# A change to a kernel

A Trainium2 kernel in Tile. Each change is traced through the code before it is run; then its result is given, and at the end why.

## The inputs

From the reference program:

~~~python
D_MODEL = 1024
BATCH = 1
SEQ = 1024
DEPTH = 1
MEM_LEN = 256
RET_HEADS = 8
RET_DK = 64
RET_DV = 64
RET_CHUNK = 128
RET_WIDTH = RET_HEADS * RET_DV
RET_THETA_BASE = 10000.0
DIFF_HEADS = 4
DIFF_DQK = 64
DIFF_DV = 2 * DIFF_DQK
DIFF_WIDTH = DIFF_HEADS * DIFF_DV
Q_BLOCK = 128
MIX_WIDTH = RET_WIDTH + DIFF_WIDTH
RET_QK_COLS = RET_HEADS * RET_DK
DIFF_QK_COLS = DIFF_HEADS * 2 * DIFF_DQK
IN_SIZES = (RET_QK_COLS, RET_QK_COLS, RET_WIDTH, RET_WIDTH, DIFF_QK_COLS, DIFF_QK_COLS, DIFF_WIDTH)
IN_COLS = 2 * RET_QK_COLS + 2 * RET_WIDTH + 2 * DIFF_QK_COLS + DIFF_WIDTH
XATTN_HEADS = 4
XATTN_DH = D_MODEL // XATTN_HEADS
FFN_HIDDEN = -(-(8 * D_MODEL) // (3 * 256)) * 256
EPS = 1e-6
kernel_name = "hymba_retention_diffattn_memxattn_swiglu"
_drawn_inputs = setup_inputs
def setup_inputs(seed: int = 0) -> dict:
    key = jax.random.key(seed)
    ks = jax.random.split(key, 24)
    f32 = jnp.float32
    def w(k, shape, fan_in):
        return jax.random.normal(k, shape, f32) * (fan_in ** -0.5)
    def gain(k, shape):
        return 1.0 + 0.02 * jax.random.normal(k, shape, f32)
    L = DEPTH
    return {
        "x": jax.random.normal(ks[0], (BATCH, SEQ, D_MODEL), f32),
        "mem": jax.random.normal(ks[1], (BATCH, MEM_LEN, D_MODEL), f32),
        "norm_mix": gain(ks[2], (L, D_MODEL)),
        "w_in": w(ks[3], (L, D_MODEL, IN_COLS), D_MODEL),
        "diff_q_gain": gain(ks[4], (L, DIFF_DQK)),
        "diff_k_gain": gain(ks[5], (L, DIFF_DQK)),
        "diff_lambda": 0.1 * jax.random.normal(ks[6], (L, 4, DIFF_DQK), f32),
        "diff_subln": gain(ks[7], (L, DIFF_DV)),
        "group_scale": gain(ks[8], (L, MIX_WIDTH)),
        "w_out": w(ks[9], (L, MIX_WIDTH, D_MODEL), MIX_WIDTH),
        "norm_x": gain(ks[10], (L, D_MODEL)),
        "norm_mem": gain(ks[11], (L, D_MODEL)),
        "xq": w(ks[12], (L, D_MODEL, D_MODEL), D_MODEL),
        "xkv": w(ks[13], (L, D_MODEL, 2 * D_MODEL), D_MODEL),
        "xq_gain": gain(ks[14], (L, XATTN_DH)),
        "xk_gain": gain(ks[15], (L, XATTN_DH)),
        "xo": w(ks[16], (L, D_MODEL, D_MODEL), D_MODEL),
        "norm_ffn": gain(ks[17], (L, D_MODEL)),
        "w_gate": w(ks[18], (L, D_MODEL, FFN_HIDDEN), D_MODEL),
        "w_up": w(ks[19], (L, D_MODEL, FFN_HIDDEN), D_MODEL),
        "w_down": w(ks[20], (L, FFN_HIDDEN, D_MODEL), FFN_HIDDEN),
    }
def setup_inputs(seed=0):
    import zlib
    import numpy as np
    out = dict(_drawn_inputs(seed))
    spreads = {}
    factors = {'diff_q_gain': 6.183,
     'diff_k_gain': 5.316,
     'diff_subln': 5.216,
     'group_scale': 4.805,
     'norm_x': 8.0,
     'norm_mem': 8.0,
     'xq_gain': 8.0,
     'xk_gain': 8.0,
     'norm_ffn': 13.698}
    for name, (base, spread) in spreads.items():
        noise = np.random.default_rng([zlib.crc32(name.encode()), seed]).standard_normal(out[name].shape)
        drawn = base * np.exp(spread * noise) if base else spread * noise
        out[name] = __import__('jax').numpy.asarray(drawn.astype(out[name].dtype))
    for name, factor in factors.items():
        out[name] = (out[name] * factor).astype(out[name].dtype)
    return out
~~~

## The kernel

This version passes the check below. Parts that the changes do not touch are left out, as marked.

~~~python
from contextlib import ExitStack
import numpy as np
import concourse.bacc as bacc
import concourse.bass as bass
import concourse.tile as tile
from concourse import bass_utils, mybir
F32 = mybir.dt.float32
F32R = mybir.dt.float32r
I32 = mybir.dt.int32
AF = mybir.ActivationFunctionType
ALU = mybir.AluOpType
AX = mybir.AxisListType
P = 128
S = 1024
D = 1024
NT = 8
KB = 8
M = 256
HID = 2816
NH = HID // P
EPS = 1e-6
MAGIC = 0x5F3759DF
FFN_CHUNKS = [4, 4, 4, 4, 4, 2]
G_MIX, G_MEM, G_GS, G_SUB, G_DQ, G_DK, G_XQ, G_XK = 0, 8, 16, 24, 25, 26, 27, 29
NG = 31
U_RET, U_DIF, U_OUT, U_KV, U_XQ, U_XO, U_GU, U_DN = 0, 16, 28, 36, 52, 60, 68, 112
NU = 134
NW, NST, NT4, NH1, NH5, LEAD = 11, 3, 6, 12, 8, 4
TC = {}
def body(ctx, tc, a, out):
    nc = tc.nc
    ve, sc, gp, sp = nc.vector, nc.scalar, nc.gpsimd, nc.sync
    class pe:
        @staticmethod
        def matmul(*args, **kw):
            return tc.keep_in_program_order(nc.tensor.matmul(*args, **kw))
        @staticmethod
        def transpose(*args, **kw):
            return tc.keep_in_program_order(nc.tensor.transpose(*args, **kw))
    cp = ctx.enter_context(tc.tile_pool(name="const", bufs=1))
    big = ctx.enter_context(tc.tile_pool(name="big", bufs=2))
    stp = ctx.enter_context(tc.tile_pool(name="stp", bufs=NST))
    up = ctx.enter_context(tc.tile_pool(name="up", bufs=NW))
    kvp = ctx.enter_context(tc.tile_pool(name="kvp", bufs=2))
    tp4 = ctx.enter_context(tc.tile_pool(name="tp4", bufs=NT4))
    sm = ctx.enter_context(tc.tile_pool(name="sm", bufs=2))
    drp = ctx.enter_context(tc.tile_pool(name="drp", bufs=1, space=bass.MemoryType.DRAM))
    ps_mm = ctx.enter_context(tc.tile_pool(name="ps_mm", bufs=2, space=bass.MemoryType.PSUM))
    ps_s = ctx.enter_context(tc.tile_pool(name="ps_s", bufs=2, space=bass.MemoryType.PSUM))
    ps_ms = ctx.enter_context(tc.tile_pool(name="ps_ms", bufs=2, space=bass.MemoryType.PSUM))
    def t4(name, dt=F32):
        return tp4.tile([P, 1024], dt, tag="t4", name=name)
    def kv8(name, dt=F32):
        return kvp.tile([P, 2, 1024], dt, tag="kv", name=name)
    def mm(name):
        return ps_mm.tile([P, 512], F32, tag="mm", name=name)
    def ms(name):
        return ps_ms.tile([P, 512], F32, tag="ms", name=name)
    def s2(name):
        return ps_s.tile([P, 1024], F32, tag="S", name=name)
    def small(n, tag, name):
        return sm.tile([P, n], F32, tag=tag, name=name)
    def bc(ap, n):
        return ap.unsqueeze(2).broadcast_to([ap.shape[0], ap.shape[1], n])
    def low(eng, dst, src, hi):
        eng.tensor_tensor(out=dst, in0=src, in1=hi.bitcast(F32), op=ALU.subtract)
    def raw(name):
        return stp.tile([P, 1024], F32, tag="st", name=name)
    def unit(i, name, eng=None, pool=None, heng=None, stage=raw):
        st = stage(f"st_{name}")
        sp.dma_start(st, a["w"][i])
        hi, lo = ((pool or up).tile([P, 1024], F32R, tag="w", name=f"u{x}_{name}") for x in "hl")
        if heng is None:
            sc.copy(hi, st)
        else:
            heng.tensor_copy(hi, st)
        low(eng or gp, lo, st, hi)
        return hi, lo
    def mm3(ps, pairs, start=True, stop=True):
        n = len(pairs)
        for i, ((lh, ll), (rh, rl)) in enumerate(pairs):
            pe.matmul(ps, lh, rh, start=start and i == 0, stop=False)
            pe.matmul(ps, lh, rl, start=False, stop=False)
            pe.matmul(ps, ll, rh, start=False, stop=stop and i == n - 1)
    def mmf(ps, pairs):
        n = len(pairs)
        for i, (l, r) in enumerate(pairs):
            pe.matmul(ps, l, r, start=i == 0, stop=i == n - 1)
    def rsqrt(ss, n, mean, name):
        xh = small(32, "rs_x", f"rx_{name}")[:, :n]
        y = small(32, "rs_y", f"ry_{name}")[:, :n]
        w = small(32, "rs_w", f"rw_{name}")[:, :n]
        ve.tensor_scalar(out=ss, in0=ss, scalar1=mean, scalar2=EPS, op0=ALU.mult, op1=ALU.add)
        ve.tensor_scalar(out=xh, in0=ss, scalar1=-0.5, scalar2=None, op0=ALU.mult)
        ve.tensor_scalar(out=y.bitcast(I32), in0=ss.bitcast(I32), scalar1=1, scalar2=None,
                         op0=ALU.logical_shift_right)
        ve.tensor_scalar(out=y.bitcast(I32), in0=y.bitcast(I32), scalar1=-1, scalar2=MAGIC,
                         op0=ALU.mult, op1=ALU.add)
        for it in range(3):
            ve.tensor_tensor(out=w, in0=y, in1=y, op=ALU.mult)
            ve.tensor_tensor(out=w, in0=w, in1=xh, op=ALU.mult)
            dst = ss if it == 2 else y
            ve.scalar_tensor_tensor(out=dst, in0=w, scalar=1.5, in1=y, op0=ALU.add, op1=ALU.mult)
    def halves(name):
        return [big.tile([P, KB, 2, 512], F32R, tag="A", name=f"{name}{h}") for h in range(2)]
    def tok(hv, k, t):
        ap = hv[t // 4]
        o = (t % 4) * P
        return ap[:, k, 0, o:o + P], ap[:, k, 1, o:o + P]
    p1 = ExitStack()
    c1 = p1.enter_context(tc.tile_pool(name="c1", bufs=1))
    h1p = p1.enter_context(tc.tile_pool(name="h1p", bufs=NH1))
    h5p = p1.enter_context(tc.tile_pool(name="h5p", bufs=NH5))
    uqp = p1.enter_context(tc.tile_pool(name="uqp", bufs=2))
    t4p = p1.enter_context(tc.tile_pool(name="t4p", bufs=3))
    def h1(name, dt=F32):
        return h1p.tile([P, 256], dt, tag="h1", name=name)
    def t4b(name):
        return t4p.tile([P, 1024], F32, tag="t4b", name=name)
    def h5(name):
        return h5p.tile([P, P], F32, tag="h5", name=name)
    def const(pool, name, shape, eng=gp):
        t = pool.tile(list(shape), F32, tag=name, name=name)
        eng.dma_start(t, a[name])
        return t
    gains = const(cp, "gains", (P, NG), eng=sc)
    xT = halves("xT")
    order = [("d", 0), ("r", 0), ("d", 1), ("r", 1), ("d", 2), ("r", 2), ("d", 3), ("r", 3)]
    def load_group(kind, g):
        if kind == "r":
            return [unit(U_RET + 4 * g + i, f"r{g}_{i}") for i in range(4)]
        return [unit(U_DIF + 3 * g + i, f"d{g}_{i}", pool=uqp if i == 0 else up) for i in range(3)]
    def load_xT(q, j):
        st = raw(f"xs{q}_{j}")
        s3 = st.rearrange("p (k t) -> p k t", k=4)
        sp.dma_start(s3, a["xT"][:, 4 * j:4 * j + 4, 256 * q:256 * q + 256])
        hv, o = xT[q // 2], 256 * (q % 2)
        for i in range(4):
            k = 4 * j + i
            g = gains[:, G_MIX + k:G_MIX + k + 1]
            sc.activation(hv[:, k, 0, o:o + 256], s3[:, i], AF.Copy, scale=g)
            ve.scalar_tensor_tensor(out=hv[:, k, 1, o:o + 256], in0=s3[:, i], scalar=g,
                                    in1=hv[:, k, 0, o:o + 256].bitcast(F32), op0=ALU.mult, op1=ALU.subtract)
    rstd = cp.tile([P, NT], F32, tag="rstd", name="rstd")
    rstd2 = cp.tile([P, NT], F32, tag="rstd2", name="rstd2")
    def token_norm(q):
        for t in (2 * q, 2 * q + 1):
            xt = t4(f"x_{t}")
            sp.dma_start(xt, a["x"][t])
            sc.activation(xt, xt, AF.Square, accum_out=rstd[:, t:t + 1])
        sl = rstd[:, 2 * q:2 * q + 2]
        with tc.high_priority():
            rsqrt(sl, 2, 1.0 / D, f"x{q}")
        ve.tensor_tensor(out=rstd2[:, 2 * q:2 * q + 2], in0=sl, in1=sl, op=ALU.mult)
        for t in (2 * q, 2 * q + 1):
            gp.tensor_scalar(out=tab[:, t], in0=tab[:, t], scalar1=rstd[:, t:t + 1], scalar2=None, op0=ALU.mult)
    w0 = [unit(U_DIF, "d0_0", eng=ve, pool=uqp)]
    load_xT(0, 0)
    load_xT(0, 1)
    w0 += [unit(U_DIF + i, f"d0_{i}", eng=(ve, gp)[i - 1], heng=ve, stage=t4) for i in (1, 2)]
    ones = const(cp, "ones", (P, 3))
    ident = const(cp, "ident", (P, P))
    tab = const(c1, "tab", (P, NT, 2, 32))
    causal = const(c1, "causal", (P, P))
    zeta = const(c1, "zeta", (P, 8))
    token_norm(0)
    for q in range(1, 4):
        load_xT(q, 0)
        load_xT(q, 1)
        token_norm(q)
    lam_t = t4("lam_t")
    lamv = lam_t[:, 0:256].rearrange("p (a d) -> p a d", a=4)
    gp.dma_start(lamv, a["lamv"])
    lp = lam_t[:, 256:384].rearrange("p (a d) -> p a d", a=2)
    lsum = small(2, "lsum", "lsum")
    neglam = cp.tile([P, 1], F32, tag="neglam", name="neglam")
    ve.tensor_tensor(out=lp, in0=lamv[:, 0::2, :], in1=lamv[:, 1::2, :], op=ALU.mult)
    ve.tensor_reduce(out=lsum, in_=lp, axis=AX.X, op=ALU.add)
    sc.activation(lsum, lsum, AF.Exp)
    ve.tensor_tensor(out=neglam, in0=lsum[:, 1:2], in1=lsum[:, 0:1], op=ALU.subtract)
    ve.tensor_scalar(out=neglam, in0=neglam, scalar1=-0.2, scalar2=None, op0=ALU.add)
    gx = cp.tile([P, 11], F32, tag="gx", name="gx")
    ve.tensor_scalar(out=gx[:, 0:4], in0=gains[:, G_GS:G_GS + 4], scalar1=0.5, scalar2=None, op0=ALU.mult)
    ve.tensor_scalar(out=gx[:, 4:8], in0=gains[:, G_GS + 4:G_GS + 8], scalar1=gains[:, G_SUB:G_SUB + 1],
                     scalar2=0.8, op0=ALU.mult, op1=ALU.mult)
    ve.tensor_scalar(out=gx[:, 8:9], in0=gains[:, G_DK:G_DK + 1], scalar1=0.125, scalar2=None, op0=ALU.mult)
    ve.tensor_scalar(out=gx[:, 9:11], in0=gains[:, G_XK:G_XK + 2], scalar1=1.0 / 16, scalar2=None, op0=ALU.mult)
    ve.tensor_tensor(out=gx[:, 9:11], in0=gx[:, 9:11], in1=gains[:, G_XQ:G_XQ + 2], op=ALU.mult)
    Rs = []
    for i in range(2):
        r = c1.tile([P, P], F32, tag=f"R{i}", name=f"R{i}")
        gp.memset(r, 0.0)
        Rs.append(r)
    mix_d = drp.tile([KB, P, S], F32, tag="mix", name="mix_d")
# ... lines 195 to 213 left out
    pend2, pend3 = [], []
    def cols(u, k, n, o=0, w=None):
        kk = 1024 // n
        b = n * (k % kk) + o
        w = n if w is None else w
        hi, lo = u[k // kk]
        return hi[:, b:b + w], lo[:, b:b + w]
    class Ret:
        def __init__(self, g, w):
            self.g, self.w = g, w
            self.msk = c1.tile([P, 2, P], F32, tag="msk", bufs=2, name=f"msk{g}")
            gp.dma_start(self.msk, a["msk"][:, g])
            self.xi = c1.tile([P, P], F32, tag="xi", bufs=2, name=f"xi{g}")
            gp.dma_start(self.xi, a["xi"][:, g])
            self.o, self.rg = t4b(f"ro{g}"), t4b(f"rg{g}")
            self.st = {}
        def gemm(self, t, i):
            if i == 0:
                self.ps = mm(f"g_r{self.g}_{t}")
            g, ps = self.g, self.ps
            mm3(ps, [(tok(xT, k, t), cols(self.w, k, 512)) for k in (2 * i, 2 * i + 1)], start=i == 0, stop=i == 3)
            if i < 3:
                return
            A, B, qk, v = (h1(f"r{x}{g}_{t}") for x in "ABqv")
            v = v[:, 0:P]
            self.st[t] = qk, v
            r32 = lambda ap: ap.rearrange("p (a b) -> p a b", b=32)
            src = r32(ps[:, 0:256])
            cosb = tab[:, t, 0:1, :].broadcast_to([P, 8, 32])
            sinb = tab[:, t, 1:2, :].broadcast_to([P, 8, 32])
            A, B, dst = r32(A), r32(B), r32(qk)
            ve.tensor_tensor(out=A, in0=src, in1=cosb, op=ALU.mult)
            ve.tensor_tensor(out=B, in0=src, in1=sinb, op=ALU.mult)
            gp.tensor_tensor(out=dst[:, 0::2, :], in0=A[:, 0::2, :], in1=B[:, 1::2, :], op=ALU.subtract)
            gp.tensor_tensor(out=dst[:, 1::2, :], in0=A[:, 1::2, :], in1=B[:, 0::2, :], op=ALU.add)
            sc.activation(v, ps[:, 256:384], AF.Copy, scale=rstd[:, t:t + 1])
            sc.activation(self.rg[:, t * P:t * P + P], ps[:, 384:512], AF.Copy, scale=rstd[:, t:t + 1])
        def e1(self, n):
            pass
        e3 = e1
        def m1(self, n):
            qk, v = self.st[n]
            nm = f"{self.g}_{n}"
# ... lines 257 to 310 left out
            def f0(last):
                sqs.append(t4(f"rsq{g}"))
                sc.activation(sqs[0], o, AF.Square)
                ve.tensor_reduce(out=ss, in_=p64(sqs[0]), axis=AX.X, op=ALU.add)
            def f1(last):
                sc.activation(sqs[0], rg, AF.Tanh, scale=0.5)
                rsqrt(ss, 16, 1.0 / 64, f"r{g}")
            def f2(last):
                ve.scalar_tensor_tensor(out=rg, in0=sqs[0], scalar=1.0, in1=rg, op0=ALU.add, op1=ALU.mult)
                gp.tensor_tensor(out=rg, in0=rg, in1=o, op=ALU.mult)
            def f3(last):
                ve.tensor_tensor(out=p64(o), in0=p64(rg), in1=bc(ss, 64), op=ALU.mult)
            fins.extend([f0, f1, f2, f3] + to_mix(o, g, gx[:, g:g + 1]))
    class Diff:
        def __init__(self, g, w):
            self.g, self.w = g, w
            self.kT = kv8(f"dkT{g}", F32R)
            self.kv = kvp.tile([P, NT, 2 * P], F32, tag="kv", name=f"dkv{g}")
            self.o = t4b(f"do{g}")
            self.q, self.ks, self.ss = {}, {}, {}
        def qgemm(self, p, i):
# ... lines 332 to 347 left out
            self.q[p] = qh, ql, sq
        def kvgemm(self, t, k0, k1):
            if k0 == 0:
                self.ps = mm(f"kv{self.g}_{t}")
            mm3(self.ps[:, 0:256], [(tok(xT, k, t), cols(self.w[1:], k, 256)) for k in range(k0, k1)],
                start=k0 == 0, stop=k1 == KB)
        def gemm(self, t, i):
            if t % 2 == 0:
                if i < 2:
                    self.qgemm(t // 2, i)
                    return
                k0, k1 = 4 * (i - 2), 4 * (i - 1)
            else:
                k0, k1 = 2 * i, 2 * i + 2
            self.kvgemm(t, k0, k1)
            if i == 3:
                sc.activation(self.kv[:, t, :], self.ps[:, 0:256], AF.Copy, scale=rstd[:, t:t + 1])
                self.ks[t] = self.kv[:, t, 0:P]
        def e1(self, t):
            g = self.g
            nm = f"{g}_{t}"
            kn = self.ks[t]
            sp_ = ms(f"dss{nm}")
            pe.matmul(sp_[:, 0:2], self.q[t // 2][2][:, (t % 2) * P:(t % 2) * P + P], ones[:, 0:2],
                      start=True, stop=True)
            ss = sm.tile([P, 4], F32, tag="dss", bufs=6, name=f"dsm{nm}")
            self.ss[t] = ss
            sk = h5(f"dks{nm}")
            sc.activation(sk, kn, AF.Square)
            p64 = lambda ap: ap.rearrange("p (a d) -> p a d", d=64)
            ve.tensor_reduce(out=ss[:, 0:2], in_=p64(sk), axis=AX.X, op=ALU.add)
            ve.tensor_scalar(out=ss[:, 2:4], in0=sp_[:, 0:2], scalar1=rstd2[:, t:t + 1], scalar2=None, op0=ALU.mult)
            rsqrt(ss, 4, 1.0 / 64, f"d{nm}")
            ve.tensor_tensor(out=p64(kn), in0=p64(kn), in1=bc(ss[:, 0:2], 64), op=ALU.mult)
            ve.tensor_scalar(out=ss[:, 2:4], in0=ss[:, 2:4], scalar1=rstd[:, t:t + 1], scalar2=None, op0=ALU.mult)
        def e3(self, t):
            tp = ms(f"dkt{self.g}_{t}")
            pe.transpose(tp[:, 0:P], self.ks.pop(t), ident)
            dst = slice(P * t, P * t + P)
            gk = gx[:, 8:9]
            sc.activation(self.kT[:, 0, dst], tp[:, 0:P], AF.Copy, scale=gk)
            ve.scalar_tensor_tensor(out=self.kT[:, 1, dst], in0=tp[:, 0:P], scalar=gk,
                                    in1=self.kT[:, 0, dst].bitcast(F32), op0=ALU.mult, op1=ALU.subtract)
        def m1(self, i):
# ... lines 392 to 397 left out
            nmx, Z, rz, cf = (sm.tile([P, 2], F32, tag=x, bufs=3, name=f"{x}{nm}") for x in ("nmx", "Z", "rz", "cf"))
# ... lines 399 to 443 left out
            def f0(last):
                sq = t4(f"dosq{g}")
                sc.activation(sq, o, AF.Square)
                ve.tensor_reduce(out=ss, in_=sq.rearrange("p (a d) -> p a d", d=P), axis=AX.X, op=ALU.add)
            def f1(last):
                rsqrt(ss, 8, 1.0 / P, f"do{g}")
            def f2(last):
                o3 = o.rearrange("p (a d) -> p a d", d=P)
                ve.tensor_tensor(out=o3, in0=o3, in1=bc(ss, P), op=ALU.mult)
            fins.extend([f0, f1, f2] + to_mix(o, 4 + g, gx[:, 4 + g:5 + g]))
    class Mem:
        def __init__(self):
# ... lines 456 to 466 left out
            self.rm = cp.tile([P, 2], F32, tag="rm", name="rm")
# ... lines 468 to 476 left out
        def load(self, c):
            if c < 8:
                self.u[c] = [unit(U_KV + 2 * c + i, f"kv{c}_{i}", eng=ve if i else gp) for i in range(2)]
        def gemm(self, c, i):
            t, h = divmod(i, 2)
            if i == 0:
                self.load(c + 2)
            if h == 0:
                self.ps = mm(f"xkv_{c}_{t}")
            ps = self.ps
            b = lambda k: slice(256 * (k % 4) + t * P, 256 * (k % 4) + t * P + P)
            mm3(ps[:, 0:256], [((self.h[k // 4][:, b(k)], self.l[k // 4][:, b(k)]), cols(self.u[c], k, 256))
                               for k in range(4 * h, 4 * h + 4)], start=h == 0, stop=h == 1)
            if h == 0:
                return
            dst = (self.kn if c < 4 else self.vx)[:, t, 256 * (c % 4):256 * (c % 4) + 256]
            sc.activation(dst, ps[:, 0:256], AF.Copy, scale=self.rm[:, t:t + 1])
            if c < 4:
                sq = h1(f"ksq{c}_{t}")
                sc.activation(sq, dst, AF.Square, accum_out=self.ssk[:, 4 * t + c:4 * t + c + 1])
            if t == 0:
                return
            load_mix(c)
            if c == 3:
                rsqrt(self.ssk, 8, 1.0 / 256, "kx")
                for j in range(2):
                    k3 = self.kn[:, j].rearrange("p (h d) -> p h d", d=256)
                    ve.tensor_tensor(out=k3, in0=k3, in1=bc(self.ssk[:, 4 * j:4 * j + 4], 256), op=ALU.mult)
    fins, late2, late3 = [], [], []
    objs, ws = {}, {0: w0}
    mem = None
    def item(n):
        if n >= 64:
            return mem, n - 64
        gi = n // NT
        if gi not in objs:
            kind, g = order[gi]
            objs[gi] = (Ret if kind == "r" else Diff)(g, ws[gi])
            if gi + 1 < len(order):
                ws[gi + 1] = load_group(*order[gi + 1])
        return objs[gi], n % NT
    def call(name, n):
        if 0 <= n < 64:
            o, t = item(n)
            getattr(o, name)(t)
    def gemm(n, parts=range(4)):
        for i in parts:
            o, t = item(n)
            o.gemm(t, i)
    kord = [g + (4 if kind == "d" else 0) for kind, g in order]
    def load_mix(i):
        if i >= len(kord) - 1:
            return
        kb = kord[i]
        st = raw(f"mixs{kb}")
        sp.dma_start(st, mix_d[kb])
        for h in range(2):
            sl = slice(512 * h, 512 * h + 512)
            sc.copy(mixT[h][:, kb, 0, :], st[:, sl])
            low(ve, mixT[h][:, kb, 1, :], st[:, sl], mixT[h][:, kb, 0, :])
    def run_fin(last=False):
        if fins:
            fins.pop(0)(last)
    def drain(lst):
        todo = list(lst)
        lst.clear()
        for f in todo:
            f()
    for n in range(LEAD):
        gemm(n, (0, 1))
        if n == LEAD - 1:
            call("e1", n - 3)
            gemm(n, (2,))
            call("e1", n - 2)
            gemm(n, (3,))
            call("e1", n - 1)
        else:
            gemm(n, (2, 3))
    for n in range(64):
        if n + LEAD == 64:
            mixT[:] = halves("mix")
        if n == 60:
            mem = Mem()
            mem.load(0)
            mem.load(1)
        pend2[:], pend3[:] = late2, late3
        late2.clear()
        late3.clear()
        if n:
            call("m1", n)
            gemm(n + LEAD, (0,))
            call("e1", n + LEAD - 1)
            gemm(n + LEAD, (1,))
            call("e3", n + LEAD - 2)
            drain(pend2)
        else:
            gemm(LEAD, (0, 1))
            call("e3", 0)
            call("e1", LEAD - 1)
            call("e3", 1)
            call("m1", 0)
            call("e3", 2)
        gemm(n + LEAD, (2,))
        run_fin()
        gemm(n + LEAD, (3,))
        drain(pend3)
    while len(fins) > 2:
        run_fin(True)
    for n in range(64 + LEAD, 72):
        gemm(n)
        if n > 64 + LEAD:
            run_fin(True)
    kn, vx = mem.kn, mem.vx
    p1.close()
    bp = ctx.enter_context(tc.tile_pool(name="bp", bufs=1))
    xr = bp.tile([P, NT, D], F32, tag="B", name="xr")
    xnp = ctx.enter_context(tc.tile_pool(name="xnp", bufs=2))
    def add_res(t, c, ps):
        sl = xr[:, t, 512 * c:512 * c + 512]
        ve.tensor_tensor(out=sl, in0=ps, in1=sl, op=ALU.add)
    def normed(dst, t, grow, name):
        sq = t4(f"sq_{name}")
        r = small(1, "rn", f"r_{name}")
        sc.activation(sq, xr[:, t, :], AF.Square, accum_out=r)
        rsqrt(r, 1, 1.0 / D, name)
        xn = xnp.tile([P, 1024], F32, tag="xn", name=f"xn_{name}")
        ve.scalar_tensor_tensor(out=xn, in0=xr[:, t, :], scalar=r, in1=grow, op0=ALU.mult, op1=ALU.mult)
        def fin():
            pt = s2(f"tr_{name}")
            for k in range(KB):
                pe.transpose(pt[:, k * P:k * P + P], xn[:, k * P:k * P + P], ident)
            hv, o = dst[t // 4], (t % 4) * P
            p3 = pt.rearrange("p (k t) -> p k t", t=P)
            sc.copy(hv[:, :, 0, o:o + P], p3)
            low(ve, hv[:, :, 1, o:o + P], p3, hv[:, :, 0, o:o + P])
        return fin
    def gain_row(name):
        g = t4(name)
        sp.dma_start(g, a[name])
        return g
    grow = gain_row("g_x")
    hT = [None, None]
    mend = []
    def put(dst, name, t):
        if t % 4 == 0:
            dst[t // 4] = big.tile([P, KB, 2, 512], F32R, tag="A", name=f"{name}{t // 4}")
    for c in range(2):
        u = [unit(U_OUT + 4 * c + i, f"wo{c}_{i}", eng=ve if i % 2 else gp) for i in range(4)]
        for t in range(NT):
            ps = mm(f"wo_{c}_{t}")
            mm3(ps, [(tok(mixT, k, t), cols(u, k, 512)) for k in kord])
            xt = t4(f"xres_{c}_{t}")[:, 0:512]
            sp.dma_start(xt, a["x"][t][:, 512 * c:512 * c + 512])
            ve.tensor_tensor(out=xr[:, t, 512 * c:512 * c + 512], in0=ps, in1=xt, op=ALU.add)
            if len(mend) == 2:
                mend.pop(0)()
            if c == 1:
                put(hT, "hT", t)
                mend.append(normed(hT, t, grow, f"x{t}"))
    h3 = [None, None]
    hd = {}
    def head(h):
        uq = [unit(U_XQ + 2 * h + i, f"xq{h}_{i}") for i in range(2)]
        uo = [unit(U_XO + 2 * h + i, f"xo{h}_{i}") for i in range(2)]
        vh = tp4.tile([P, 2, 2, 256], F32R, tag="t4", name=f"xv{h}")
        vsl = vx[:, :, 256 * h:256 * h + 256]
        sc.copy(vh[:, :, 0, :], vsl)
        low(gp, vh[:, :, 1, :], vsl, vh[:, :, 0, :])
        hd[h] = [uq, uo, vh, None]
    def head_k(h):
        kT = tp4.tile([P, 2, 2, 256], F32R, tag="t4", name=f"xkT{h}")
        tp = ms(f"xkt{h}")
        for i in range(2):
            for t in range(2):
                pe.transpose(tp[:, i * 256 + t * P:i * 256 + t * P + P],
                             kn[:, t, 256 * h + i * P:256 * h + i * P + P], ident)
        for i in range(2):
            gk = gx[:, 9 + i:10 + i]
            sc.activation(kT[:, i, 0, :], tp[:, i * 256:i * 256 + 256], AF.Copy, scale=gk)
            ve.scalar_tensor_tensor(out=kT[:, i, 1, :], in0=tp[:, i * 256:i * 256 + 256], scalar=gk,
                                    in1=kT[:, i, 0, :].bitcast(F32), op0=ALU.mult, op1=ALU.subtract)
        hd[h][3] = kT
    def two(ap):
        return ap.rearrange("p (i t) -> p i t", i=2)
    def part2(name, src):
        t = tp4.tile([P, 2, 2, 256], F32R, tag="t4", name=name)
        sc.copy(t[:, :, 0, :], src)
        low(ve, t[:, :, 1, :], src, t[:, :, 0, :])
        return t
    st = {}
    def xG(n):
        h, p = divmod(n, 4)
        if p == 0:
            head(h)
        uq = hd[h][0]
        hv, o = hT[p // 2], 256 * (p % 2)
        ps = mm(f"xq{n}")
        for i in range(2):
            mm3(ps[:, 256 * i:256 * i + 256],
                [(cols(uq, k, 256, i * P, P), (hv[:, k, 0, o:o + 256], hv[:, k, 1, o:o + 256])) for k in range(KB)])
        sq = t4(f"xsq{n}")[:, 0:512]
        qT = part2(f"xqT{n}", two(ps))
        sc.activation(sq, ps, AF.Square)
        ve.tensor_tensor(out=sq[:, 0:256], in0=sq[:, 0:256], in1=sq[:, 256:512], op=ALU.add)
        st[n] = [qT, sq]
    def xS(n):
        h, p = divmod(n, 4)
        qT, sq = st[n]
        kT = hd[h][3]
        sp_ = ms(f"xss{n}")
        for e in range(2):
            pe.matmul(sp_[:, e:e + 1], sq[:, e * P:e * P + P], ones[:, 2:3], start=True, stop=True)
        rq = small(2, "rq", f"rq{n}")
        ve.tensor_copy(rq, sp_[:, 0:2])
        rsqrt(rq, 2, 1.0 / 256, f"q{n}")
        s = s2(f"xs{n}")
        for e in range(2):
            mm3(s[:, 256 * e:256 * e + 256],
                [((qT[:, i, 0, e * P:e * P + P], qT[:, i, 1, e * P:e * P + P]), (kT[:, i, 0, :], kT[:, i, 1, :]))
                 for i in range(2)])
        nmx, Z = small(2, "xnm", f"xm{n}"), small(2, "xZ", f"xZ{n}")
        ve.tensor_reduce(out=nmx, in_=two(s[:, 0:512]), axis=AX.X, op=ALU.max, negate=True)
        ve.tensor_tensor(out=nmx, in0=nmx, in1=rq, op=ALU.mult)
        pr = t4(f"xp{n}")[:, 0:512]
        for e in range(2):
            sc.activation(pr[:, 256 * e:256 * e + 256], s[:, 256 * e:256 * e + 256], AF.Exp,
                          bias=nmx[:, e:e + 1], scale=rq[:, e:e + 1], accum_out=Z[:, e:e + 1])
        ve.reciprocal(Z, Z)
        ve.tensor_tensor(out=two(pr), in0=two(pr), in1=bc(Z, 256), op=ALU.mult)
        st[n] = pr
    def xT_(n):
        pr = st[n]
        tp = ms(f"xpt{n}")
        for mt in range(2):
            for e in range(2):
                pe.transpose(tp[:, 256 * mt + e * P:256 * mt + e * P + P],
                             pr[:, 256 * e + mt * P:256 * e + mt * P + P], ident)
        st[n] = part2(f"xpT{n}", two(tp))
    def xO(n):
        pT, vh = st[n], hd[n // 4][2]
        ot = ms(f"xot{n}")
        for i in range(2):
            mm3(ot[:, 256 * i:256 * i + 256],
                [((vh[:, mt, 0, i * P:i * P + P], vh[:, mt, 1, i * P:i * P + P]), (pT[:, mt, 0, :], pT[:, mt, 1, :]))
                 for mt in range(2)])
        st[n] = part2(f"xoT{n}", two(ot))
    def xX(n, parts=range(4)):
        h, p = divmod(n, 4)
        oT, uo = st[n], hd[h][1]
        for e, c in [divmod(i, 2) for i in parts]:
            t = 2 * p + e
            ps = mm(f"xo{n}_{e}_{c}")
            mm3(ps, [((oT[:, i, 0, e * P:e * P + P], oT[:, i, 1, e * P:e * P + P]),
                      cols(uo[i:i + 1], 0, 1024, 512 * c, 512)) for i in range(2)])
            add_res(t, c, ps)
            if h == 3 and c == 1:
                put(h3, "h3T", t)
                mend.append(normed(h3, t, hd["g"], f"f{t}"))
    xG(0)
    mend.pop(0)()
    head_k(0)
    for n in range(15):
        old = list(mend)
        mend.clear()
        xS(n)
        xG(n + 1)
        if n == 11:
            hd["g"] = gain_row("g_ffn")
        xT_(n)
        drain(old)
        if n > 0:
            xX(n - 1)
        if n % 4 == 3:
            head_k(n // 4 + 1)
        xO(n)
    xS(15)
    old = list(mend)
    mend.clear()
    xX(14)
    xT_(15)
    drain(old)
    xO(15)
    j0 = 0
    for ci, cn in enumerate(FFN_CHUNKS):
        gts, ugs = [None] * cn, {}
        def gate_up(jj, h, mid=None):
            j = j0 + jj
            if h == 0:
                ugs[jj] = [unit(U_GU + 2 * j + i, f"gu{j}_{i}") for i in range(2)]
                if jj < 2:
                    kvt = kv8(f"gT{j}", F32R)
                    gts[jj] = (kvt[:, 0], kvt[:, 1])
                else:
                    gts[jj] = (t4(f"gTh{j}", F32R), t4(f"gTl{j}", F32R))
            ug, gt = ugs[jj], gts[jj]
            ps = s2(f"gu{j}_{h}")
            for i in range(2):
                if i and mid is not None:
                    mid()
                mm3(ps[:, 512 * i:512 * i + 512],
                    [(cols(ug[i:i + 1], k, P), (h3[h][:, k, 0, :], h3[h][:, k, 1, :])) for k in range(KB)])
            sl = t4(f"sl{j}_{h}")[:, 0:512]
            hs = slice(512 * h, 512 * h + 512)
            sc.activation(sl, ps[:, 0:512], AF.Silu)
            ve.tensor_tensor(out=sl, in0=ps[:, 512:1024], in1=sl, op=ALU.mult)
            sc.copy(gt[0][:, hs], sl)
            low(gp, gt[1][:, hs], sl, gt[0][:, hs])
        if ci == 0:
            gate_up(0, 0)
            xX(15)
            mend.pop(0)()
            mend.pop(0)()
            gate_up(1, 0, lambda: drain(mend))
            gate_up(0, 1)
            gate_up(1, 1)
        for jj in range(0 if ci else 2, cn):
            gate_up(jj, 0)
            gate_up(jj, 1)
        wd = [unit(U_DN + j0 + i, f"dn{j0 + i}") for i in range(cn)]
# ... lines 796 to 834 left out
    def units(m):
        n = m.shape[1]
        kk = 1024 // n
        return m.reshape(KB // kk, kk, P, n).transpose(0, 2, 1, 3).reshape(KB // kk, P, 1024)
# ... lines 839 to 843 left out
        u.append(units(np.concatenate([cut(2560, 128, g), cut(3072, 128, g)], axis=1)))
# ... lines 845 to 865 left out
def build(arrays):
    nc = bacc.Bacc("TRN2", target_bir_lowering=False, num_devices=1)
    aps = {k: nc.dram_tensor(f"in_{k}_dram", v.shape, mybir.dt.from_np(v.dtype), kind="ExternalInput").ap()
           for k, v in arrays.items()}
    out = nc.dram_tensor("out_0_dram", (NT, P, D), F32, kind="ExternalOutput").ap()
    with tile.TileContext(nc, **TC) as tc:
        with ExitStack() as ctx:
            body(ctx, tc, aps, out)
    return nc
# ... lines 875 to 883 left out
~~~

## The check

Each version is built for the chip and then run in the instruction-level simulator with its race detector on. The run must end, and the outputs must be finite and agree with the reference within bounds. A version can fail by a data race, a semaphore race, a deadlock, NaN or inf, wrong values, a read of memory that it has not written, or a refusal by the build. The simulator fills memory that was never written with NaN and refuses most reads of bytes that still belong to an earlier tile. Tile gives a tile its slot at its first write; tiles of one tag take their slots in the order in which the code first writes them, while other ready work may be reordered; a deadlock over slots is found when the kernel is built. The race detector takes semaphore waits and drains, with what follows from them, as order. Queue order serves between TensorE's matmuls and transposes, except in the row-tile case below; on another engine it does not order a compute instruction's write after an earlier compute instruction's read, whatever the distance. It also counts as data races, when nothing orders them, two engines on one PSUM bank and 32-partition quadrant, reads included; two matmuls from different row tiles of one tiling mode into one bank and quadrant; and two Pool instructions in which different Q7 cores both read or both write the same 16 partitions, the cores being counted from each operand's start partition. A wait on an engine's compute instruction covers its earlier compute instructions. Most reads of SBUF or PSUM bytes last written under another tensor's name are refused, padding included.

## Change 1, to the kernel above

~~~diff
--- before.py
+++ after.py
@@ -27,6 +27,9 @@
 NU = 134
 NW, NST, NT4, NH1, NH5, LEAD = 11, 3, 6, 12, 8, 4
 TC = {}
+PIN = True
+AT_R = (0, 2, 3, 5)
+AT_D = (0, 2, 3)
 def body(ctx, tc, a, out):
     nc = tc.nc
     ve, sc, gp, sp = nc.vector, nc.scalar, nc.gpsimd, nc.sync
@@ -66,12 +69,14 @@
         eng.tensor_tensor(out=dst, in0=src, in1=hi.bitcast(F32), op=ALU.subtract)
     def raw(name):
         return stp.tile([P, 1024], F32, tag="st", name=name)
-    def unit(i, name, eng=None, pool=None, heng=None, stage=raw):
+    def unit(i, name, eng=None, pool=None, heng=None, stage=raw, pin=False):
         st = stage(f"st_{name}")
         sp.dma_start(st, a["w"][i])
         hi, lo = ((pool or up).tile([P, 1024], F32R, tag="w", name=f"u{x}_{name}") for x in "hl")
         if heng is None:
-            sc.copy(hi, st)
+            c = sc.copy(hi, st)
+            if pin:
+                tc.keep_in_program_order(c)
         else:
             heng.tensor_copy(hi, st)
         low(eng or gp, lo, st, hi)
@@ -90,15 +95,18 @@
         xh = small(32, "rs_x", f"rx_{name}")[:, :n]
         y = small(32, "rs_y", f"ry_{name}")[:, :n]
         w = small(32, "rs_w", f"rw_{name}")[:, :n]
+        ve.tensor_scalar(out=xh, in0=ss, scalar1=-0.5 * mean, scalar2=-0.5 * EPS, op0=ALU.mult, op1=ALU.add)
         ve.tensor_scalar(out=ss, in0=ss, scalar1=mean, scalar2=EPS, op0=ALU.mult, op1=ALU.add)
-        ve.tensor_scalar(out=xh, in0=ss, scalar1=-0.5, scalar2=None, op0=ALU.mult)
         ve.tensor_scalar(out=y.bitcast(I32), in0=ss.bitcast(I32), scalar1=1, scalar2=None,
                          op0=ALU.logical_shift_right)
         ve.tensor_scalar(out=y.bitcast(I32), in0=y.bitcast(I32), scalar1=-1, scalar2=MAGIC,
                          op0=ALU.mult, op1=ALU.add)
         for it in range(3):
-            ve.tensor_tensor(out=w, in0=y, in1=y, op=ALU.mult)
-            ve.tensor_tensor(out=w, in0=w, in1=xh, op=ALU.mult)
+            if n == 1:
+                ve.scalar_tensor_tensor(out=w, in0=y, scalar=xh, in1=y, op0=ALU.mult, op1=ALU.mult)
+            else:
+                ve.tensor_tensor(out=w, in0=y, in1=y, op=ALU.mult)
+                ve.tensor_tensor(out=w, in0=w, in1=xh, op=ALU.mult)
             dst = ss if it == 2 else y
             ve.scalar_tensor_tensor(out=dst, in0=w, scalar=1.5, in1=y, op0=ALU.add, op1=ALU.mult)
     def halves(name):
@@ -124,20 +132,36 @@
         eng.dma_start(t, a[name])
         return t
     gains = const(cp, "gains", (P, NG), eng=sc)
+    lam_t = c1.tile([P, 384], F32, tag="lam", name="lam_t")
+    lamv = lam_t[:, 0:256].rearrange("p (a d) -> p a d", a=4)
+    sc.dma_start(lamv, a["lamv"])
     xT = halves("xT")
     order = [("d", 0), ("r", 0), ("d", 1), ("r", 1), ("d", 2), ("r", 2), ("d", 3), ("r", 3)]
-    def load_group(kind, g):
+    def load_part(kind, g, i):
         if kind == "r":
-            return [unit(U_RET + 4 * g + i, f"r{g}_{i}") for i in range(4)]
-        return [unit(U_DIF + 3 * g + i, f"d{g}_{i}", pool=uqp if i == 0 else up) for i in range(3)]
-    def load_xT(q, j):
-        st = raw(f"xs{q}_{j}")
-        s3 = st.rearrange("p (k t) -> p k t", k=4)
-        sp.dma_start(s3, a["xT"][:, 4 * j:4 * j + 4, 256 * q:256 * q + 256])
+            return unit(U_RET + 4 * g + i, f"r{g}_{i}", eng=gp, pin=PIN)
+        return unit(U_DIF + 3 * g + i, f"d{g}_{i}", pool=uqp if i == 0 else up, pin=PIN)
+    xst, xnt = {}, {}
+    def load_x(q, stages, first=True):
+        for j in range(2):
+            st = stages[j](f"xs{q}_{j}")
+            xst[q, j] = st.rearrange("p (k t) -> p k t", k=4)
+            sp.dma_start(xst[q, j], a["xT"][:, 4 * j:4 * j + 4, 256 * q:256 * q + 256])
+        for t in (2 * q, 2 * q + 1):
+            xnt[t] = stages[2 + t % 2](f"x_{t}")
+            sp.dma_start(xnt[t], a["x"][t])
+    def split_x(q, j):
+        s3 = xst.pop((q, j))
         hv, o = xT[q // 2], 256 * (q % 2)
-        for i in range(4):
+        gs = [gains[:, G_MIX + k:G_MIX + k + 1] for k in range(4 * j, 4 * j + 4)]
+        if q and j in (0, 1):
+            gp.tensor_tensor(out=s3, in0=s3, in1=bc(gains[:, G_MIX + 4 * j:G_MIX + 4 * j + 4], 256), op=ALU.mult)
+            hi, lo = (hv[:, 4 * j:4 * j + 4, x, o:o + 256] for x in range(2))
+            sc.copy(hi, s3)
+            low(ve, lo, s3, hi)
+            return
+        for i, g in enumerate(gs):
             k = 4 * j + i
-            g = gains[:, G_MIX + k:G_MIX + k + 1]
             sc.activation(hv[:, k, 0, o:o + 256], s3[:, i], AF.Copy, scale=g)
             ve.scalar_tensor_tensor(out=hv[:, k, 1, o:o + 256], in0=s3[:, i], scalar=g,
                                     in1=hv[:, k, 0, o:o + 256].bitcast(F32), op0=ALU.mult, op1=ALU.subtract)
@@ -145,8 +169,7 @@
     rstd2 = cp.tile([P, NT], F32, tag="rstd2", name="rstd2")
     def token_norm(q):
         for t in (2 * q, 2 * q + 1):
-            xt = t4(f"x_{t}")
-            sp.dma_start(xt, a["x"][t])
+            xt = xnt.pop(t)
             sc.activation(xt, xt, AF.Square, accum_out=rstd[:, t:t + 1])
         sl = rstd[:, 2 * q:2 * q + 2]
         with tc.high_priority():
@@ -155,30 +178,24 @@
         for t in (2 * q, 2 * q + 1):
             gp.tensor_scalar(out=tab[:, t], in0=tab[:, t], scalar1=rstd[:, t:t + 1], scalar2=None, op0=ALU.mult)
     w0 = [unit(U_DIF, "d0_0", eng=ve, pool=uqp)]
-    load_xT(0, 0)
-    load_xT(0, 1)
+    for j in range(2):
+        st = raw(f"xs0_{j}")
+        xst[0, j] = st.rearrange("p (k t) -> p k t", k=4)
+        sp.dma_start(xst[0, j], a["xT"][:, 4 * j:4 * j + 4, 0:256])
+        split_x(0, j)
     w0 += [unit(U_DIF + i, f"d0_{i}", eng=(ve, gp)[i - 1], heng=ve, stage=t4) for i in (1, 2)]
     ones = const(cp, "ones", (P, 3))
     ident = const(cp, "ident", (P, P))
     tab = const(c1, "tab", (P, NT, 2, 32))
     causal = const(c1, "causal", (P, P))
     zeta = const(c1, "zeta", (P, 8))
-    token_norm(0)
-    for q in range(1, 4):
-        load_xT(q, 0)
-        load_xT(q, 1)
-        token_norm(q)
-    lam_t = t4("lam_t")
-    lamv = lam_t[:, 0:256].rearrange("p (a d) -> p a d", a=4)
-    gp.dma_start(lamv, a["lamv"])
-    lp = lam_t[:, 256:384].rearrange("p (a d) -> p a d", a=2)
-    lsum = small(2, "lsum", "lsum")
-    neglam = cp.tile([P, 1], F32, tag="neglam", name="neglam")
-    ve.tensor_tensor(out=lp, in0=lamv[:, 0::2, :], in1=lamv[:, 1::2, :], op=ALU.mult)
-    ve.tensor_reduce(out=lsum, in_=lp, axis=AX.X, op=ALU.add)
-    sc.activation(lsum, lsum, AF.Exp)
-    ve.tensor_tensor(out=neglam, in0=lsum[:, 1:2], in1=lsum[:, 0:1], op=ALU.subtract)
-    ve.tensor_scalar(out=neglam, in0=neglam, scalar1=-0.2, scalar2=None, op0=ALU.add)
+    for j in range(2):
+        st = t4(f"xs1_{j}")
+        xst[1, j] = st.rearrange("p (k t) -> p k t", k=4)
+        sp.dma_start(xst[1, j], a["xT"][:, 4 * j:4 * j + 4, 256:512])
+    for t in range(4):
+        xnt[t] = (t4 if t < 2 else raw)(f"x_{t}")
+        sp.dma_start(xnt[t], a["x"][t])
     gx = cp.tile([P, 11], F32, tag="gx", name="gx")
     ve.tensor_scalar(out=gx[:, 0:4], in0=gains[:, G_GS:G_GS + 4], scalar1=0.5, scalar2=None, op0=ALU.mult)
     ve.tensor_scalar(out=gx[:, 4:8], in0=gains[:, G_GS + 4:G_GS + 8], scalar1=gains[:, G_SUB:G_SUB + 1],
@@ -361,7 +378,7 @@
                 k0, k1 = 2 * i, 2 * i + 2
             self.kvgemm(t, k0, k1)
             if i == 3:
-                sc.activation(self.kv[:, t, :], self.ps[:, 0:256], AF.Copy, scale=rstd[:, t:t + 1])
+                sc.copy(self.kv[:, t, :], self.ps[:, 0:256])
                 self.ks[t] = self.kv[:, t, 0:P]
         def e1(self, t):
             g = self.g
@@ -376,10 +393,13 @@
             sc.activation(sk, kn, AF.Square)
             p64 = lambda ap: ap.rearrange("p (a d) -> p a d", d=64)
             ve.tensor_reduce(out=ss[:, 0:2], in_=p64(sk), axis=AX.X, op=ALU.add)
-            ve.tensor_scalar(out=ss[:, 2:4], in0=sp_[:, 0:2], scalar1=rstd2[:, t:t + 1], scalar2=None, op0=ALU.mult)
+            ve.tensor_copy(ss[:, 2:4], sp_[:, 0:2])
+            ve.tensor_scalar(out=ss, in0=ss, scalar1=rstd2[:, t:t + 1], scalar2=None, op0=ALU.mult)
             rsqrt(ss, 4, 1.0 / 64, f"d{nm}")
+            ve.tensor_scalar(out=ss, in0=ss, scalar1=rstd[:, t:t + 1], scalar2=None, op0=ALU.mult)
             ve.tensor_tensor(out=p64(kn), in0=p64(kn), in1=bc(ss[:, 0:2], 64), op=ALU.mult)
-            ve.tensor_scalar(out=ss[:, 2:4], in0=ss[:, 2:4], scalar1=rstd[:, t:t + 1], scalar2=None, op0=ALU.mult)
+            v = self.kv[:, t, P:2 * P]
+            gp.tensor_scalar(out=v, in0=v, scalar1=rstd[:, t:t + 1], scalar2=None, op0=ALU.mult)
         def e3(self, t):
             tp = ms(f"dkt{self.g}_{t}")
             pe.transpose(tp[:, 0:P], self.ks.pop(t), ident)
@@ -512,8 +532,6 @@
         if gi not in objs:
             kind, g = order[gi]
             objs[gi] = (Ret if kind == "r" else Diff)(g, ws[gi])
-            if gi + 1 < len(order):
-                ws[gi + 1] = load_group(*order[gi + 1])
         return objs[gi], n % NT
     def call(name, n):
         if 0 <= n < 64:
@@ -522,6 +540,14 @@
     def gemm(n, parts=range(4)):
         for i in parts:
             o, t = item(n)
+            if i == 0 and NT <= n < 56:
+                gi = n // NT + 1
+                kind = order[gi][0]
+                at = AT_R if kind == "r" else AT_D
+                if t in at:
+                    j = at.index(t)
+                    if True:
+                        ws.setdefault(gi, []).append(load_part(*order[gi], j))
             o.gemm(t, i)
     kord = [g + (4 if kind == "d" else 0) for kind, g in order]
     def load_mix(i):
@@ -542,16 +568,32 @@
         lst.clear()
         for f in todo:
             f()
-    for n in range(LEAD):
-        gemm(n, (0, 1))
-        if n == LEAD - 1:
-            call("e1", n - 3)
-            gemm(n, (2,))
-            call("e1", n - 2)
-            gemm(n, (3,))
-            call("e1", n - 1)
-        else:
-            gemm(n, (2, 3))
+    gemm(0, (0, 1))
+    token_norm(0)
+    gemm(0, (2, 3))
+    split_x(1, 0)
+    gemm(1)
+    split_x(1, 1)
+    load_x(2, (raw, t4, t4, t4))
+    gemm(2, (0, 1))
+    token_norm(1)
+    split_x(2, 0)
+    call("e1", 0)
+    gemm(2, (2, 3))
+    split_x(2, 1)
+    load_x(3, (t4, t4, t4, raw))
+    call("e1", 1)
+    lp = lam_t[:, 256:384].rearrange("p (a d) -> p a d", a=2)
+    lsum = small(2, "lsum", "lsum")
+    neglam = cp.tile([P, 1], F32, tag="neglam", name="neglam")
+    tc.keep_in_program_order(ve.tensor_tensor(out=lp, in0=lamv[:, 0::2, :], in1=lamv[:, 1::2, :], op=ALU.mult))
+    ve.tensor_reduce(out=lsum, in_=lp, axis=AX.X, op=ALU.add)
+    sc.activation(lsum, lsum, AF.Exp)
+    ve.tensor_tensor(out=neglam, in0=lsum[:, 1:2], in1=lsum[:, 0:1], op=ALU.subtract)
+    ve.tensor_scalar(out=neglam, in0=neglam, scalar1=-0.2, scalar2=None, op0=ALU.add)
+    gemm(3)
+    token_norm(2)
+    split_x(3, 0)
     for n in range(64):
         if n + LEAD == 64:
             mixT[:] = halves("mix")
@@ -564,22 +606,25 @@
         late3.clear()
         if n:
             call("m1", n)
-            gemm(n + LEAD, (0,))
-            call("e1", n + LEAD - 1)
-            gemm(n + LEAD, (1,))
-            call("e3", n + LEAD - 2)
-            drain(pend2)
-        else:
-            gemm(LEAD, (0, 1))
+        gemm(n + LEAD, (0,))
+        call("e1", n + LEAD - (1 if n else 2))
+        gemm(n + LEAD, (1,))
+        if n == 0:
             call("e3", 0)
-            call("e1", LEAD - 1)
-            call("e3", 1)
-            call("m1", 0)
-            call("e3", 2)
+        call("e3", n + LEAD - (2 if n else 3))
+        if n == 0:
+            call("m1", n)
+            split_x(3, 1)
+            call("e1", 3)
+            token_norm(3)
+            ws[1] = [load_part(*order[1], i) for i in range(4)]
+        drain(pend2)
         gemm(n + LEAD, (2,))
         run_fin()
         gemm(n + LEAD, (3,))
         drain(pend3)
+        if n == 0:
+            call("e3", 2)
     while len(fins) > 2:
         run_fin(True)
     for n in range(64 + LEAD, 72):
@@ -591,24 +636,29 @@
     bp = ctx.enter_context(tc.tile_pool(name="bp", bufs=1))
     xr = bp.tile([P, NT, D], F32, tag="B", name="xr")
     xnp = ctx.enter_context(tc.tile_pool(name="xnp", bufs=2))
+    hfp = ctx.enter_context(tc.tile_pool(name="hfp", bufs=2))
     def add_res(t, c, ps):
         sl = xr[:, t, 512 * c:512 * c + 512]
         ve.tensor_tensor(out=sl, in0=ps, in1=sl, op=ALU.add)
-    def normed(dst, t, grow, name):
-        sq = t4(f"sq_{name}")
+    def xnp_tile(name):
+        return xnp.tile([P, 1024], F32, tag="xn", name=name)
+    def normed(dst, t, grow, name, pool=None):
         r = small(1, "rn", f"r_{name}")
-        sc.activation(sq, xr[:, t, :], AF.Square, accum_out=r)
+        xn = (pool or xnp_tile)(f"xn_{name}")
+        sc.activation(xn, xr[:, t, :], AF.Square, accum_out=r)
         rsqrt(r, 1, 1.0 / D, name)
-        xn = xnp.tile([P, 1024], F32, tag="xn", name=f"xn_{name}")
         ve.scalar_tensor_tensor(out=xn, in0=xr[:, t, :], scalar=r, in1=grow, op0=ALU.mult, op1=ALU.mult)
-        def fin():
-            pt = s2(f"tr_{name}")
-            for k in range(KB):
-                pe.transpose(pt[:, k * P:k * P + P], xn[:, k * P:k * P + P], ident)
+        def fin(pool=None):
             hv, o = dst[t // 4], (t % 4) * P
-            p3 = pt.rearrange("p (k t) -> p k t", t=P)
-            sc.copy(hv[:, :, 0, o:o + P], p3)
-            low(ve, hv[:, :, 1, o:o + P], p3, hv[:, :, 0, o:o + P])
+            n = KB if pool is None else KB // 2
+            for k0 in range(0, KB, n):
+                pt = (pool or s2)(f"tr_{name}_{k0}")
+                for k in range(n):
+                    pe.transpose(pt[:, k * P:k * P + P], xn[:, (k0 + k) * P:(k0 + k + 1) * P], ident)
+                p3 = pt.rearrange("p (k t) -> p k t", t=P)
+                ks = slice(k0, k0 + n)
+                sc.copy(hv[:, ks, 0, o:o + P], p3)
+                low(ve, hv[:, ks, 1, o:o + P], p3, hv[:, ks, 0, o:o + P])
         return fin
     def gain_row(name):
         g = t4(name)
@@ -628,11 +678,15 @@
             xt = t4(f"xres_{c}_{t}")[:, 0:512]
             sp.dma_start(xt, a["x"][t][:, 512 * c:512 * c + 512])
             ve.tensor_tensor(out=xr[:, t, 512 * c:512 * c + 512], in0=ps, in1=xt, op=ALU.add)
-            if len(mend) == 2:
-                mend.pop(0)()
-            if c == 1:
-                put(hT, "hT", t)
-                mend.append(normed(hT, t, grow, f"x{t}"))
+            if c == 0:
+                continue
+            put(hT, "hT", t)
+            mend.append(normed(hT, t, grow, f"x{t}", pool=t4 if t % 2 else None))
+            if t == 3:
+                mend.pop(0)(ms)
+                mend.pop(0)(ms)
+            elif t in (4, 5):
+                mend.pop(0)(ms)
     h3 = [None, None]
     hd = {}
     def head(h):
@@ -670,25 +724,28 @@
             head(h)
         uq = hd[h][0]
         hv, o = hT[p // 2], 256 * (p % 2)
-        ps = mm(f"xq{n}")
+        ps = s2(f"xq{n}")[:, 0:512]
         for i in range(2):
             mm3(ps[:, 256 * i:256 * i + 256],
                 [(cols(uq, k, 256, i * P, P), (hv[:, k, 0, o:o + 256], hv[:, k, 1, o:o + 256])) for k in range(KB)])
-        sq = t4(f"xsq{n}")[:, 0:512]
+        sq = hfp.tile([P, 512], F32, tag="xsq", bufs=1, name=f"xsq{n}")
         qT = part2(f"xqT{n}", two(ps))
         sc.activation(sq, ps, AF.Square)
         ve.tensor_tensor(out=sq[:, 0:256], in0=sq[:, 0:256], in1=sq[:, 256:512], op=ALU.add)
         st[n] = [qT, sq]
-    def xS(n):
-        h, p = divmod(n, 4)
+    def xR(n):
         qT, sq = st[n]
-        kT = hd[h][3]
         sp_ = ms(f"xss{n}")
         for e in range(2):
             pe.matmul(sp_[:, e:e + 1], sq[:, e * P:e * P + P], ones[:, 2:3], start=True, stop=True)
         rq = small(2, "rq", f"rq{n}")
         ve.tensor_copy(rq, sp_[:, 0:2])
         rsqrt(rq, 2, 1.0 / 256, f"q{n}")
+        st[n] = [qT, rq]
+    def xS(n):
+        h, p = divmod(n, 4)
+        qT, rq = st[n]
+        kT = hd[h][3]
         s = s2(f"xs{n}")
         for e in range(2):
             mm3(s[:, 256 * e:256 * e + 256],
@@ -697,7 +754,7 @@
         nmx, Z = small(2, "xnm", f"xm{n}"), small(2, "xZ", f"xZ{n}")
         ve.tensor_reduce(out=nmx, in_=two(s[:, 0:512]), axis=AX.X, op=ALU.max, negate=True)
         ve.tensor_tensor(out=nmx, in0=nmx, in1=rq, op=ALU.mult)
-        pr = t4(f"xp{n}")[:, 0:512]
+        pr = hfp.tile([P, 512], F32, tag="xp", bufs=1, name=f"xp{n}")
         for e in range(2):
             sc.activation(pr[:, 256 * e:256 * e + 256], s[:, 256 * e:256 * e + 256], AF.Exp,
                           bias=nmx[:, e:e + 1], scale=rq[:, e:e + 1], accum_out=Z[:, e:e + 1])
@@ -732,9 +789,12 @@
             if h == 3 and c == 1:
                 put(h3, "h3T", t)
                 mend.append(normed(h3, t, hd["g"], f"f{t}"))
+    mend.pop(0)(mm)
     xG(0)
-    mend.pop(0)()
+    mend.pop(0)(mm)
     head_k(0)
+    xR(0)
+    mend.pop(0)(mm)
     for n in range(15):
         old = list(mend)
         mend.clear()
@@ -743,23 +803,31 @@
         if n == 11:
             hd["g"] = gain_row("g_ffn")
         xT_(n)
-        drain(old)
-        if n > 0:
-            xX(n - 1)
+        if n == 0:
+            old[0](mm)
+        else:
+            for i in range(2):
+                if old:
+                    old[i]()
+                xX(n - 1, (2 * i,))
+                if i:
+                    xR(n + 1)
+                xX(n - 1, (2 * i + 1,))
+        if n == 0:
+            xR(n + 1)
         if n % 4 == 3:
             head_k(n // 4 + 1)
         xO(n)
     xS(15)
-    old = list(mend)
-    mend.clear()
-    xX(14)
+    xX(14, (0, 1))
+    mend.pop(0)()
+    xX(14, (2, 3))
     xT_(15)
-    drain(old)
-    xO(15)
+    mend.pop(0)()
     j0 = 0
     for ci, cn in enumerate(FFN_CHUNKS):
         gts, ugs = [None] * cn, {}
-        def gate_up(jj, h, mid=None):
+        def gate_up(jj, h, mid={}):
             j = j0 + jj
             if h == 0:
                 ugs[jj] = [unit(U_GU + 2 * j + i, f"gu{j}_{i}") for i in range(2)]
@@ -770,11 +838,13 @@
                     gts[jj] = (t4(f"gTh{j}", F32R), t4(f"gTl{j}", F32R))
             ug, gt = ugs[jj], gts[jj]
             ps = s2(f"gu{j}_{h}")
-            for i in range(2):
-                if i and mid is not None:
-                    mid()
-                mm3(ps[:, 512 * i:512 * i + 512],
-                    [(cols(ug[i:i + 1], k, P), (h3[h][:, k, 0, :], h3[h][:, k, 1, :])) for k in range(KB)])
+            for i in range(4):
+                if i in mid:
+                    mid[i]()
+                ks = range(4 * (i % 2), 4 * (i % 2) + 4)
+                mm3(ps[:, 512 * (i // 2):512 * (i // 2) + 512],
+                    [(cols(ug[i // 2:i // 2 + 1], k, P), (h3[h][:, k, 0, :], h3[h][:, k, 1, :])) for k in ks],
+                    start=i % 2 == 0, stop=i % 2 == 1)
             sl = t4(f"sl{j}_{h}")[:, 0:512]
             hs = slice(512 * h, 512 * h + 512)
             sc.activation(sl, ps[:, 0:512], AF.Silu)
@@ -782,11 +852,11 @@
             sc.copy(gt[0][:, hs], sl)
             low(gp, gt[1][:, hs], sl, gt[0][:, hs])
         if ci == 0:
-            gate_up(0, 0)
-            xX(15)
-            mend.pop(0)()
-            mend.pop(0)()
-            gate_up(1, 0, lambda: drain(mend))
+            gate_up(0, 0, {2: lambda: xO(15)})
+            for i in range(2):
+                mend.pop(0)(mm)
+                xX(15, (2 * i, 2 * i + 1))
+            gate_up(1, 0, {2: lambda: mend.pop(0)(mm), 3: lambda: mend.pop(0)(mm)})
             gate_up(0, 1)
             gate_up(1, 1)
         for jj in range(0 if ci else 2, cn):
~~~

### Trace

1. Hunks, in order.
- Constants `PIN`, `AT_R`, `AT_D`. `unit` may pin its ACT copy of `hi`.
- `rsqrt`: `xh` comes from the raw `ss`; the n == 1 path fuses two ops.
- `lam_t` leaves tag t4 for `c1` (1536 B), loaded from the ACT queue.
- `load_group` becomes `load_part`; `load_x` and `split_x` replace `load_xT`; the prologue interleaves loads with GEMMs.
- `kvgemm` output is no longer scaled; `e1` applies `rstd2` and `rstd`, and Pool scales v.
- `item` no longer loads weights; `gemm` loads one unit at chosen t. Loop n = 0 is reordered.
- `hfp` (tags xsq, xp), `normed`/`fin` with optional pools, the wo drain schedule.
- `xG` uses `s2`; `xR` splits from `xS`; the tail and `gate_up` take `mid` as a dictionary.

2. `rsqrt`. Does `xh` see the right value? `xh = ss*(-0.5*mean) - 0.5*EPS`, and the next line makes `ss = ss*mean + EPS`, so `xh` = -0.5 times the new `ss`. The in-place write follows a read on the same engine; Tile records the WAR from the access history and emits the wait. For n == 1, `(y*xh)*y` with `xh` a [P,1] pointer equals the old product. Closed.

3. Diff scaling. With raw kn, `ss[:,0:2]` is the sum of kn²; times `rstd2[t]` it is the normalised sum. After `rsqrt`, times `rstd[t]`, `p64(kn)*bc(ss[:, 0:2])` applies both factors. `ss[:,2:4]` receives the same three steps as before. v gets `rstd[t]` from Pool in SBUF, as the Trainium skill's PSUM page requires of Pool. `qgemm` is partly left out; q's rstd factor comes through `ss[:,2:4]`, which indicates that it needs none.

4. Are `rstd`/`rstd2` columns written before use? `token_norm(0)` precedes `e1(0)` and `e1(1)`; `token_norm(1)` precedes `e1(2)` at n = 0 and `e1(3)`; `token_norm(2)` precedes `e1(4)` at n = 1; `token_norm(3)` runs at n = 0, before `e1(6)`. The first Ret GEMM is n = 8, after all of `tab` is scaled. Closed.

5. Is xT written before each GEMM? GEMMs 0 and 1 read tokens 0–255, split with q = 0. GEMM 2 reads 256–511, after `split_x(1,0)` and `split_x(1,1)`. GEMM 4 (loop n = 0) reads 512–767, after both `split_x(2,·)`. GEMM 6 (n = 2) reads 768–1023, after `split_x(3,1)` at n = 0. In `split_x` for q > 0, s3 is [P,4,256], `bc` of a [P,4] gain gives [P,4,256], and the hi/lo slices are [P,4,256]. Shapes agree.

6. Prologue slots. Tag t4 (6): st_d0_1, st_d0_2, xs1_0, xs1_1, x_0, x_1. Then xs2_1, x_4, x_5 reuse consumed ones; then xs3_0, xs3_1, x_6 arrive with x_4, x_5 alive: five known tiles. Tag st (3): st_d0_0, xs0_0, xs0_1, then x_2, x_3, xs2_0, x_7, each after an earlier reader written sooner in the code. `stages[2 + t % 2]` gives x_7 `raw`. No cycle.

7. e3 and m1 order. n = 0: e1(2), e3(0), e3(1), m1(0), e1(3), e3(2) at the end. n = 1: m1(1), e1(4), e3(3). Key block n is transposed before m1(n), and e1(t) precedes e3(t) every time. m1's body is partly left out; its causal key range is already available.

8. Tag w, 11 slots, with pinned hi copies. Can a pinned copy block the GEMM that would free it? d0_1 and d0_2 hold 4; r0 at n = 0 adds h0 l0 h1 l1 h2 l2 h3, reaching 11. The twelfth is l3, an unpinned Pool `low`, freed after GEMM 7. Group r0 (n = 8–15): 8 held, d1_1 takes 2 at t = 2, d1_2's hi is the eleventh at t = 3; its lo waits for r0_0, released after GEMM 15 part 0, and is used only at GEMM 16 part 3. Group d1: 4 + 7 at t = 5, again with only l3 waiting, until d1_1's last read in GEMM 23. No pinned copy waits on a later GEMM. uqp: d1_0 at n = 8 follows d0_0's last use in GEMM 6.

9. `ws`. At n = 8–15, gi = 2 gets j = 0, 1, 2 at t = 0, 2, 3; n = 48–55 fills gi = 7. `ws[1]` is set at n = 0, before `item(8)` at n = 4. Each list is complete before `item(8*gi)` builds the object. Closed.

10. SBUF. Printed p1 tiles: 2048 + 512 + 32 + 1024 + 2048 + 1024 + 1536 (c1) + 12288 + 4096 + 8192 + 12288 = 45088 B. After p1: 32768 + 8192 + 4096 = 45056 B. The long-lived pools are 65536 + 12288 + 45056 + 16384 + 24576 = 163840. Peak 208928, plus roughly 2.7 KB of cp and sm, against about 212992. It fits on the printed lines, with `__init__` and others left out, so some uncertainty stays.

11. wo drain. x0, x2, x4, x6 take xnp; x1, x3, x5, x7 take t4. At t = 3, fins x0 and x1 run; x4 (t = 4) reuses x0's slot; x2's fin at t = 4 frees x6's slot. hT0 is first written at t = 3 after `wo_1_3`, mixT[0]'s last reader; hT1 is first written by x4's fin, after `wo_1_7`. The two 512-wide halves fill `hv` k 0–3 and 4–7 completely.

12. Cross attention. x7's fin at n = 0 precedes `xG(3)`; x4 and x5 precede `xG(2)`. xsq(n) is last read in `xR(n)`, before `xG(n+1)`; xp(n) is last read in `xT_(n)`, so one buffer each suffices. rq has at most two live. At n = 11, t4 holds vh2, vh3, qT12, g, xpT11, kT3: six; is xoT11 stuck? `part2` follows the `ot` matmuls, which end vh2 and xpT11. Closed.

13. Tail, xnp with 2 slots. f0 and f1 appear at n = 13; at n = 14 f0's fin precedes f2 and f1's precedes f3. After the loop, `xX(14, (0, 1))` creates f4 while f2 and f3 live: a cycle? f4's Square waits for f2's transposes, issued by the next `mend.pop(0)()`. Those need only f2 and an `s2` slot, and no later rs tile comes between. f5 likewise waits for f3; `xT_(15)` and `xS(15)` hold no `rsqrt`. It resolves.

14. `gate_up`. i = 0 starts and i = 1 stops bank one; i = 2, 3 do bank two; interposed work uses ms or mm banks, so no `first_mm` clears an open group. `xO(15)` in the first call precedes `xX(15)`. All f0–f3 are in h3[0] before it; f6 and f7 finish before `gate_up(0, 1)` reads h3[1].

15. Weighing. No fault is certain or shown possible. The riskiest new accesses are the pinned hi copies on tag w, closed by the unpinned `low(eng or gp, lo, st, hi)` being the only twelfth slot. Residual risk is space and slot use in unseen lines. The forecast is that the version should pass.

Verdict before the run: it passes the check (chance of passing: 83 in 100).

### Result

The version passed the check.

## Why change 1 passed

A near version was refused by the build:

~~~text
ValueError: I-265: Engine Pool is invalid for TensorScalarPtr instruction. Must be DVE. A scalar_tensor_tensor runs only on the Vector engine (DVE), and the compiler refuses the program. Use nc.vector.scalar_tensor_tensor
  line 937, in kernel: nc = build(arrays)
  line 933, in build: body(ctx, tc, aps, out)
  line 564, in body: split_x(1, 0)
  line 160, in split_x: eng.scalar_tensor_tensor(out=hv[:, k, 1, o:o + 256], in0=s3[:, i], scalar=g,
~~~

From that version to this one (the hunks that bear on the fault; 4 others are left out):

~~~diff
--- before.py
+++ after.py
@@ -153,11 +154,16 @@
         s3 = xst.pop((q, j))
         hv, o = xT[q // 2], 256 * (q % 2)
-        for i in range(4):
+        gs = [gains[:, G_MIX + k:G_MIX + k + 1] for k in range(4 * j, 4 * j + 4)]
+        if q and j in (0, 1):
+            gp.tensor_tensor(out=s3, in0=s3, in1=bc(gains[:, G_MIX + 4 * j:G_MIX + 4 * j + 4], 256), op=ALU.mult)
+            hi, lo = (hv[:, 4 * j:4 * j + 4, x, o:o + 256] for x in range(2))
+            sc.copy(hi, s3)
+            low(ve, lo, s3, hi)
+            return
+        for i, g in enumerate(gs):
             k = 4 * j + i
-            g = gains[:, G_MIX + k:G_MIX + k + 1]
             sc.activation(hv[:, k, 0, o:o + 256], s3[:, i], AF.Copy, scale=g)
-            eng = gp if q and i % 2 else ve
-            eng.scalar_tensor_tensor(out=hv[:, k, 1, o:o + 256], in0=s3[:, i], scalar=g,
-                                     in1=hv[:, k, 0, o:o + 256].bitcast(F32), op0=ALU.mult, op1=ALU.subtract)
+            ve.scalar_tensor_tensor(out=hv[:, k, 1, o:o + 256], in0=s3[:, i], scalar=g,
+                                    in1=hv[:, k, 0, o:o + 256].bitcast(F32), op0=ALU.mult, op1=ALU.subtract)
     rstd = cp.tile([P, NT], F32, tag="rstd", name="rstd")
     rstd2 = cp.tile([P, NT], F32, tag="rstd2", name="rstd2")
~~~

The place closest to breaking is `split_x` for q > 0, where the gain multiply moves to Pool. There the passing version issues `gp.tensor_tensor(out=s3, in0=s3, in1=bc(...), op=ALU.mult)`, with s3 and the broadcast gains both [P, 4, 256]. ACT then copies `hi`, and `low(ve, lo, s3, hi)` subtracts on the Vector engine. Both read s3 after the in-place product, an order Tile derives from the accesses. The only `scalar_tensor_tensor` left in `split_x`, on the q = 0 path, is `ve.`.

The near version chose `eng = gp if q and i % 2 else ve` and called `eng.scalar_tensor_tensor`. At `split_x(1, 0)`, q = 1, so i = 1 is the first trip that takes Pool. The build refused there: "Engine Pool is invalid for TensorScalarPtr instruction. Must be DVE". `split_x(0, j)` had stayed on `ve` throughout.

The deciding rule comes from the message: a `scalar_tensor_tensor` runs only on the Vector engine. The rule does not cover every Pool instruction with a pointer scalar: `gp.tensor_scalar` with `rstd[:, t:t + 1]` builds here, in `token_norm` and in `e1`.

The trace in hindsight. The forecast was right.

The step that decided it is the closing weighing, which ranked the pinned copies on tag w as the riskiest access. Step 5 checked only the shapes of the new Pool multiply in `split_x`; its engine legality, the point on which the near version fell, was never tested. The reasons for a pass are therefore partial.

Recounted: 45088, 45056, 163840 and 208928 bytes hold, as do the eleven slots of tag w and the six t4 tiles at n = 11.

Step 3 (q scaling), step 7 (`m1`) and step 10 (space) rest partly on left-out lines, and step 8 on the builder's handling of the pin. The pass settles these doubts for the build and the simulator; a chip run is not run.

To carry over. When a change moves an elementwise operation to Pool, or picks its engine by a loop index, check each instruction form against the engine it can reach: here `scalar_tensor_tensor` was refused on Pool, while `tensor_tensor` on SBUF operands was accepted.
